# A change to a kernel

A Trainium2 kernel in Tile for eight cores. Each change is traced through the code before it is run; then its result is given, and at the end why.

## The inputs

From the reference program:

~~~python
D_MODEL = 1024
BATCH = 1
SEQ = 2048
DEPTH = 1
D_MIX = D_MODEL
D_GLA = D_MIX // 2
D_CONV = D_MIX - D_GLA
GLA_HEADS = 4
GLA_DV = D_GLA // GLA_HEADS
GLA_DK = GLA_DV // 2
GLA_DQK = GLA_HEADS * GLA_DK
GLA_LOWRANK = 16
GATE_NORMALIZER = 16.0
CHUNK = 64
CONF_KERNEL = 31
CONF_GROUPS = 4
FFN_HIDDEN = 2816
FFN_KERNEL = 3
N_MOD = 6
EPS = 1e-6
SPLITS = (GLA_DQK, 2 * GLA_DQK, 2 * GLA_DQK + D_GLA, 2 * GLA_DQK + 2 * D_GLA,
          2 * GLA_DQK + 2 * D_GLA + GLA_LOWRANK)
IN_COLS = 2 * GLA_DQK + 2 * D_GLA + GLA_LOWRANK + 2 * D_CONV
kernel_name = "hymba_gla_conformer_convffn_adaln"
_drawn_inputs = setup_float32
def setup_float32(seed: int = 0) -> dict:
    key = jax.random.key(0)
    ks = jax.random.split(key, 22)
    def nrm(k, shape, scale):
        return jax.random.normal(k, shape, jnp.float32) * scale
    F2 = 2 * FFN_HIDDEN
    return {
        "x": nrm(ks[0], (BATCH, SEQ, D_MODEL), 1.0),
        "c": nrm(ks[1], (BATCH, D_MODEL), 1.0),
        "ada_w": nrm(ks[2], (DEPTH, D_MODEL, N_MOD * D_MODEL), D_MODEL ** -0.5),
        "ada_b": nrm(ks[3], (DEPTH, N_MOD * D_MODEL), 0.02),
        "norm1_g": 1.0 + nrm(ks[4], (DEPTH, D_MODEL), 0.02),
        "w_in": nrm(ks[5], (DEPTH, D_MODEL, IN_COLS), D_MODEL ** -0.5),
        "w_alpha": nrm(ks[6], (DEPTH, GLA_LOWRANK, GLA_DQK), GLA_LOWRANK ** -0.5),
        "b_alpha": nrm(ks[7], (DEPTH, GLA_DQK), 0.1),
        "gla_norm_g": 1.0 + nrm(ks[8], (DEPTH, GLA_DV), 0.02),
        "conf_dw_w": nrm(ks[9], (DEPTH, CONF_KERNEL, D_CONV), CONF_KERNEL ** -0.5),
        "conf_dw_b": nrm(ks[10], (DEPTH, D_CONV), 0.02),
        "conf_gn_g": 1.0 + nrm(ks[11], (DEPTH, D_CONV), 0.02),
        "conf_gn_b": nrm(ks[12], (DEPTH, D_CONV), 0.02),
        "conf_pw_w": nrm(ks[13], (DEPTH, D_CONV, D_CONV), D_CONV ** -0.5),
        "conf_pw_b": nrm(ks[14], (DEPTH, D_CONV), 0.02),
        "w_out": nrm(ks[15], (DEPTH, D_MIX, D_MODEL), D_MIX ** -0.5),
        "norm2_g": 1.0 + nrm(ks[16], (DEPTH, D_MODEL), 0.02),
        "w_up": nrm(ks[17], (DEPTH, D_MODEL, F2), D_MODEL ** -0.5),
        "ffn_dw_w": nrm(ks[18], (DEPTH, FFN_KERNEL, F2), FFN_KERNEL ** -0.5),
        "ffn_dw_b": nrm(ks[19], (DEPTH, F2), 0.02),
        "w_down": nrm(ks[20], (DEPTH, FFN_HIDDEN, D_MODEL), FFN_HIDDEN ** -0.5),
        "final_g": 1.0 + nrm(ks[21], (D_MODEL,), 0.02),
    }
def setup_float32(seed=0):
    import zlib
    import numpy as np
    out = dict(_drawn_inputs(seed))
    spreads = {}
    factors = {'norm1_g': 3.88,
     'gla_norm_g': 7.395,
     'conf_dw_b': 27.143,
     'conf_gn_g': 64.0,
     'conf_gn_b': 64.0,
     'conf_pw_b': 57.264,
     'norm2_g': 13.232,
     'ffn_dw_b': 14.087,
     'final_g': 7.694}
    for name, (base, spread) in spreads.items():
        noise = np.random.default_rng([zlib.crc32(name.encode()), seed]).standard_normal(out[name].shape)
        drawn = base * np.exp(spread * noise) if base else spread * noise
        out[name] = __import__('jax').numpy.asarray(drawn.astype(out[name].dtype))
    for name, factor in factors.items():
        out[name] = (out[name] * factor).astype(out[name].dtype)
    return out
def setup_inputs():
    return {k: jnp.asarray(v).astype(jnp.bfloat16) for k, v in setup_float32(0).items()}
~~~

## The kernel

This version passes the check below. Parts that the changes do not touch are left out, as marked.

~~~python
import concourse.bass as bass
from concourse import mybir
from concourse.kernels.custom_comms.operand import get_peer_info
from concourse.libnrt import ArmIdentity
from concourse.masks import make_identity
BF = mybir.dt.bfloat16
F32 = mybir.dt.float32
AF = mybir.ActivationFunctionType
OP = mybir.AluOpType
P = 128
EPS = 1e-6
NT = 288
# ... lines 13 to 16 left out
def kernel(tc, ins, outs):
    nc = tc.nc
    out = outs[0]
    x = ins["x"][0]
    V, A, G, T, S = nc.vector, nc.scalar, nc.gpsimd, nc.tensor, nc.sync
# ... lines 22 to 25 left out
    with ExitStack() as es:
        wp = es.enter_context(tc.sbuf_pool(name="wp", bufs=1))
        lp = es.enter_context(tc.sbuf_pool(name="lp", bufs=1))
        ps = es.enter_context(tc.psum_pool(name="ps", bufs=6))
        mid = tc.sbuf_pool(name="mid", bufs=1)
        mp = mid.__enter__()
        es.enter_context(tc.manual_schedule(engines={ET.PE, ET.Activation, ET.SP, ET.DVE, ET.Pool}))
        def bank(name, shape=None, dtype=F32):
            return ps.tile(shape or [P, 512], dtype, tag="bank", name=name)
        def abank(name, shape=None, dtype=F32):
            return ps.tile(shape or [P, 512], dtype, tag="abank", bufs=2, name=name)
        ev1 = lp.tile([P, 8, 2], F32, name="ev1")
        ev2 = lp.tile([P, 8, 4], F32, name="ev2")
        ev3 = mp.tile([P, 8, 256], BF, name="ev3")
        ev0 = mp.tile([P, 8, 2], F32, name="ev0")
        ev4 = lp.tile([P, 8, 16], BF, name="ev4")
        kp_ = lambda v: v.rearrange("(k p) -> k p", p=P)
        R1 = lp.tile([20, P], BF, name="R1")
        w_in = ins["w_in"][0].rearrange("(k p) f -> p k f", p=P)
        ada = ins["ada_w"][0].rearrange("(k p) f -> p k f", p=P)
        ada1 = wp.tile([P, 8, 256], BF, tag="wup", bufs=6, name="ada1")
        xo = mp.tile([P, 2, 1024], BF, tag="a4", name="xo")
        xh = mp.tile([HALO, 1024], BF, name="xh")
        wal = lp.tile([P, 8, 32], BF, name="wal")
        walpha = lp.tile([P, 256], BF, name="walpha")
        G.memset(wal[:], 0.0)
        G.memset(walpha[:], 0.0)
        A.dma_start(out=R1[0:8, :], in_=kp_(ins["c"][0]))
        A.preload_act_table_set("silu_and_others")
        A.dma_start(out=R1[8:16, :], in_=kp_(ins["norm1_g"][0]))
        A.dma_start(out=R1[18:20, :], in_=kp_(ins["b_alpha"][0]))
        S.dma_start(out=xo[:, 0, :], in_=x[bass.ds(pid * 256, P), :])
        S.dma_start(out=ada1[:], in_=ada[:, :, bass.ds(pid * 256, 256)])
        S.dma_start(out=R1[16:18, :], in_=kp_(ins["ada_b"][0, bass.ds(pid * 256, 256)]))
        hrow = ((pid + 7) % 8) * 256 + 224
        S.dma_start(out=xh[:], in_=x[bass.ds(hrow, HALO), :])
# ... lines 62 to 67 stand in the diff
        for nm, n in (("norm2_g", 8), ("gla_norm_g", 1), ("conf_dw_b", 4), ("conf_gn_g", 4),
                      ("conf_gn_b", 4), ("conf_pw_b", 4), ("ffn_dw_b", 44)):
            small.append((R2[r0:r0 + n, :], kp_(ins[nm][0])))
            r0 += n
        fdw = ins["ffn_dw_w"][0].rearrange("t (k p) -> t k p", p=P)
        small.append((R2[69:113, :], fdw[2]))
        small.append((R2[113:121, :], kp_(ins["final_g"])))
        R3 = lp.tile([92, P], BF, name="R3")
        small.append((R3[88:92, :], kp_(ins["ada_b"][0, bass.ds(pid * 512 + 2048, 512)])))
        small.append((R3[0:88, :], fdw[0:2].rearrange("t k p -> (t k) p")))
        Q = lp.tile([P, 4, 32], BF, name="Q")
        cw = ins["conf_dw_w"][0]
        for m in range(8):
            n = 4 if m < 7 else 3
            small.insert(0, (Q[16 * m:16 * m + 16, 0:n, :], cw[4 * m:4 * m + n, :].rearrange("s (g c) -> g s c", c=32)))
        small.reverse()
        def smalls(n):
            for _ in range(min(n, len(small))):
                d, sr = small.pop()
                S.dma_start(out=d, in_=sr)
        sync = mybir.DependencyInfo(mybir.DependencyClass.Sync, mybir.DependencyReason.DATA)
        issued = []
        queue = []
        wu = []
        for j in range(2):
            t = wp.tile([P, 8, 2, 256], BF, tag=f"t{2 + j}", name=f"wu{j}")
            queue.append((t[:, :, 1, :], w_in[:, :, 2064 + 256 * j:2064 + 256 * j + 256]))
            queue.append((t[:, :, 0, :], w_in[:, :, 1552 + 256 * j:1552 + 256 * j + 256]))
            wu.append(t)
        wv = wp.tile([P, 8, 512], BF, tag="t1", name="wv")
        for j in range(2):
            queue.append((wv[:, :, 256 * j:256 * j + 256], w_in[:, :, 512 + 256 * j:768 + 256 * j]))
        ada2 = wp.tile([P, 8, 512], BF, tag="wup", bufs=6, name="ada2")
        for j in range(2):
            queue.append((ada2[:, :, 256 * j:256 * j + 256], ada[:, :, bass.ds(pid * 512 + 2048 + 256 * j, 256)]))
        wg = wp.tile([P, 8, 512], BF, tag="t4", name="wg")
        for j in range(2):
            queue.append((wg[:, :, 256 * j:256 * j + 256], w_in[:, :, 1024 + 256 * j:1280 + 256 * j]))
        wpw = wp.tile([P, 4, 512], BF, tag="t5", name="wpw")
        queue.append((wpw[:], ins["conf_pw_w"][0].rearrange("(k p) f -> p k f", p=P)))
        wo = wp.tile([P, 8, 1024], BF, tag="wo", name="wo")
        wosrc = ins["w_out"][0].rearrange("(k p) f -> p k f", p=P)
        for j in (2, 3, 0, 1):
            queue.append((wo[:, 2 * j:2 * j + 2, :], wosrc[:, 2 * j:2 * j + 2, :]))
        wusrc = ins["w_up"][0].rearrange("(k p) f -> p k f", p=P)
        wdsrc = ins["w_down"][0].rearrange("(k p) f -> p k f", p=P)
        wup, wd = [], []
        def need_up(j):
            t = wp.tile([P, 8, 2, 256], BF, tag="wup", bufs=6, name=f"wup{j}")
            queue.append((t[:, :, 0, :], wusrc[:, :, 256 * j:256 * j + 256]))
            queue.append((t[:, :, 1, :], wusrc[:, :, 2816 + 256 * j:2816 + 256 * j + 256]))
            wup.append(t)
        def need_down(j):
            n = 4 if j < 5 else 2
            t = wp.tile([P, n, 1024], BF, tag=f"t{j}", name=f"wd{j}")
            for hf in range(n // 2):
                queue.append((t[:, 2 * hf:2 * hf + 2, :], wdsrc[:, 4 * j + 2 * hf:4 * j + 2 * hf + 2, :]))
            wd.append(t)
        def bulk(n, after=None, ahead=3):
            for _ in range(n):
                dst, src = queue.pop(0)
                ld = S.dma_start(out=dst, in_=src)
                if after is not None:
                    tc.add_manual_dep(ld.ins, after.ins.name, sync, reason="order of loads")
                elif len(issued) >= ahead:
                    tc.add_manual_dep(ld.ins, issued[-ahead].ins.name, sync, reason="order of loads")
                issued.append(ld)
        ident = lp.tile([P, P], BF, name="ident")
        make_identity(nc, ident[:])
        G.memset(Q[:], 0.0)
        warm = lp.tile([P, 256], BF, name="warm")
        V.memset(warm[:], 0.0)
        onesf = lp.tile([P, 256], F32, name="onesf")
        nhalf = lp.tile([P, 3], F32, name="nhalf")
# ... lines 142 to 144 left out
        ones = lp.tile([P, P], BF, name="ones")
        V.memset(ones[:], 1.0 / 128.0)
        epsb = lp.tile([P, 1], F32, name="epsb")
        V.memset(epsb[:], EPS)
        tab = lp.tile([P, 32], F32, name="tab")
# ... lines 150 to 153 left out
        rmask = lp.tile([P, 8], F32, name="rmask")
        V.tensor_copy(rmask[:], tab[:, bass.ds(8 - vpid, 8)])
        onehot = lp.tile([P, 8], F32, name="onehot")
        V.tensor_copy(onehot[:], tab[:, bass.ds(24 - vpid, 8)])
        V.memset(onesf[:], 1.0)
        cent = lp.tile([P, P], BF, name="cent")
        V.tensor_scalar(cent[:], ident[:], -1.0 / 128.0, None, op0=OP.add)
        D4 = lp.tile([P, 32], BF, name="D4")
        for s in range(4):
            V.tensor_copy(D4[32 * s:32 * s + 32, :], ident[32 * s:32 * s + 32, 32 * s:32 * s + 32])
        with tc.collective(replica_groups=GROUPS, shared_outs=[ev0[:], ev1[:], ev2[:], ev3[:], ev4[:]], sems=5) as cc:
            def transpose_rows(R, n, name):
                pt = bank(name + "p", [P, 128], BF)
                T.transpose(pt[:, 0:n], R[0:n, :], ident[0:n, 0:n])
                return pt
            rp = bank("rp", [P, 128], BF)
            wb = bank("wb", [P, 264])
            def warmup(n):
                for _ in range(n):
                    T.matmul(wb[:, 0:256], lhsT=ident[:], rhs=warm[:], start=True, stop=True, skip_group_check=True)
            T.transpose(rp[:, 64:72], R1[0:8, :], ident[0:8, 0:8])
            warmup(8)
            cact = lp.tile([P, 8], BF, name="cact")
# ... lines 177 to 180 left out
            xT = lp.tile([P, 8, 256], BF, name="xT")
            def stat(t):
                n = P if t < 2 else HALO
                src = xo[:, t, :] if t < 2 else xh[:]
                A.activation(junk[0:n, :], src, AF.Square, accum_out=ss[0:n, t:t + 1])
            def scale(t):
                n = P if t < 2 else HALO
                c = slice(t, t + 1)
                V.tensor_scalar(rst[0:n, c], ss[0:n, c], 1.0 / 1024.0, EPS, op0=OP.mult, op1=OP.add)
                G.tensor_tensor(rst[0:n, c], rst[0:n, c], nhalf[0:n, c], op=OP.pow)
            def diag(t):
                n = P if t < 2 else HALO
                c = slice(t, t + 1)
                V.tensor_scalar(DH[0:n, t, 0:n], ident[0:n, 0:n], rst[0:n, c], None, op0=OP.mult)
            def raw(t):
                pt = abank("xtp", [P, 8, P], BF)
                for k in range(8):
                    T.transpose(pt[:, k, :], xo[:, t, k * P:(k + 1) * P], ident[:])
                return pt
            pt0 = raw(0)
            stat(0)
# ... lines 202 to 208 stand in the diff
                for k in range(8):
                    T.matmul(m1p[:, j:j + 1], lhsT=ada1[:, k, j * P:(j + 1) * P], rhs=cact[:, k:k + 1],
                             start=(k == 0), stop=(k == 7), skip_group_check=True)
            T.transpose(rp[:, 0:20], R1[0:20, :], ident[0:20, 0:20])
            c1 = lp.tile([P, 12], F32, name="c1")
            V.tensor_copy(c1[:], rp[:, 8:20])
            m1 = lp.tile([P, 2], F32, name="m1")
# ... lines 216 to 221 stand in the diff
            pt1 = raw(1)
            stat(1)
            scale(1)
# ... lines 225 to 231 stand in the diff
            for q in range(4):
                S.dma_start(out=walpha[32 * q:32 * q + 16, :], in_=ins["w_alpha"][0])
            for _ in range(6):
# ... lines 235 to 241 stand in the diff
                             rhs=DH[:, t, :], start=True, stop=True, skip_group_check=True)
                else:
                    T.matmul(xns[k][:, 0:HALO], lhsT=xh[:, k * P:(k + 1) * P], rhs=DH[0:HALO, 2, 0:HALO],
                             start=True, stop=True, skip_group_check=True)
            def fill(k, n):
# ... lines 247 to 263 stand in the diff
            nbal = lp.tile([P, 2], F32, name="nbal")
            V.tensor_scalar(nbal[:], c1[:, 10:12], -1.0, None, op0=OP.mult)
            hT = mp.tile([P, 8, NT], BF, tag="hT", name="hT")
            for k in range(8):
                if k % 2:
                    A.activation(hT[:, k, :], xns[k][:, 0:NT], AF.Identity, bias=ev1f[:, k:k + 1], scale=a1[:, k:k + 1])
                else:
                    V.tensor_scalar(hT[:, k, :], xns[k][:, 0:NT], a1[:, k:k + 1], ev1f[:, k:k + 1], op0=OP.mult, op1=OP.add)
            own = slice(HALO, NT)
            cmask = lp.tile([P, P], BF, name="cmask")
            G.memset(cmask[:], 1.0)
            G.affine_select(out=cmask[:], in_=cmask[:], compare_op=OP.is_ge, fill=0.0, base=0, pattern=[[1, P]],
                            channel_multiplier=-1)
            G.memset(cmask[0:64, 64:128], 0.0)
            def proj(pt_ap, w, cols, tok):
                for k in range(8):
                    T.matmul(pt_ap, lhsT=w[:, k, cols], rhs=hT[:, k, tok], start=(k == 0), stop=(k == 7))
            kp = abank("kp", [P, 2, 256])
            for k in range(8):
                for j in range(2):
                    T.matmul(kp[:, j, :], lhsT=wqk[:, k, 256 + j * P:384 + j * P], rhs=hT[:, k, own],
                             start=(k == 0 and j == 0), stop=(k == 7), skip_group_check=True)
            alp = bank("alp", [P, 256])
            for kk in range(2):
                for q in range(4):
                    T.matmul(alp[32 * q:32 * q + 32, :], lhsT=wal[:, 4 * kk + q, :], rhs=hT[:, 4 * kk + q, own],
                             start=(kk == 0), stop=(kk == 1), tile_position=(0, 32 * q), skip_group_check=True)
            alr = mp.tile([P, 256], BF, tag="alr", name="alr")
            A.copy(alr[:], alp[:])
            lg = bank("lg", [P, 2, 256])
            qpp = abank("qpp", [P, 2, 256])
            proj(qpp[:, 0, :], wqk, slice(0, P), own)
            for j in range(2):
                T.matmul(lg[:, j, :], lhsT=walpha[:, j * P:(j + 1) * P], rhs=alr[:], start=True, stop=True)
            proj(qpp[:, 1, :], wqk, slice(P, 2 * P), own)
            sp = mp.tile([P, 2, 256], F32, tag="sp", name="sp")
            GF = mp.tile([P, 2, 256], F32, name="GF")
            for j in range(2):
                A.activation(sp[:, j, :], lg[:, j, :], AF.Softplus, bias=nbal[:, j:j + 1], scale=-1.0)
                V.tensor_tensor_scan(GF[:, j, :], onesf[:], sp[:, j, :], 0.0, op0=OP.mult, op1=OP.add)
# ... lines 304 to 307 left out
            V.tensor_tensor(D1[:], GF8, ref.to_broadcast([P, 8, 64]), op=OP.subtract)
            snd0 = mp.tile([P, 2], F32, name="snd0")
            G.tensor_copy(snd0[:].unsqueeze(2), GF[:, :, 255:256])
            inc0 = cc.remote_dma_broadcast_einops(ev0[:], snd0[:], remote_sem=cc.sems[4], repeat="R p f -> S p R f")
# ... lines 312 to 314 left out
            G.memset(prev[:], 0.0)
            GF4 = GF[:].rearrange("p j (c t) -> p j c t", t=64)
            G.tensor_copy(prev[:, :, 1:4], GF4[:, :, 0:3, 63])
            prv = prev[:].rearrange("p j c -> p (j c)").unsqueeze(2)
            smv = [sm[:, i, :].unsqueeze(2) for i in range(4)]
            G.tensor_tensor(smv[0], ref, prv, op=OP.subtract)
            G.tensor_copy(smv[1], ref)
            G.tensor_tensor(smv[2], last, ref, op=OP.subtract)
            G.tensor_tensor(smv[3], last, prv, op=OP.subtract)
# ... lines 324 to 334 left out
            bc = lambda i: sme[:, i, :].unsqueeze(2).to_broadcast([P, 8, 64])
# ... lines 336 to 339 left out
            def uproj(ct):
                gp = bank("gp", [P, NT])
# ... lines 342 to 366 left out
            WC = mp.tile([P, 8, 16, 32], BF, tag="WC", name="WC")
# ... lines 368 to 478 left out
            inc3 = cc.remote_dma_broadcast_einops(ev3[:], snd[:], remote_sem=cc.sems[2], repeat="R p f -> S p R f")
# ... lines 480 to 488 left out
            inc2 = cc.remote_dma_broadcast_einops(ev2[:], m2[:], remote_sem=cc.sems[1], repeat="R p f -> S p R f")
# ... lines 490 to 494 left out
            gt1, sh2, sc2, gt2 = ev2f[:, 0:8], ev2f[:, 8:16], ev2f[:, 16:24], ev2f[:, 24:32]
            bulk(4, ahead=2)
            scT = mp.tile([P, 2, 2, 2, P], BF, tag="scT", name="scT")
            for par in range(2):
# ... lines 499 to 505 left out
                V.tensor_tensor(scT[:, par].rearrange("p j t i -> p (j t) i"), sc[:].rearrange("p j t i -> p (j t) i"),
                                cmask[:].unsqueeze(1).to_broadcast([P, 4, P]), op=OP.mult)
# ... lines 508 to 516 left out
            def gate(j, par):
                if par == 0:
                    gps[j] = bank("gp2", [P, 2, 256])
                h = 2 * j + par
                proj(gps[j][:, par, :], wg, slice(h * P, (h + 1) * P), own)
                if par:
                    V.tensor_copy(sg[:, j], gps[j][:])
            oT = [abank("oT0", [P, 2, 256]), abank("oT1", [P, 2, 256])]
            Sb = mp.tile([P, 2, P], BF, tag="alr", name="Sb")
            def o_intra():
                for par in range(2):
                    for j in range(2):
                        h = 2 * j + par
                        for t in range(2):
                            T.matmul(oT[par][:, j, t * P:(t + 1) * P], lhsT=vv[:, t, h * P:(h + 1) * P],
                                     rhs=scT[:, par, j, t, :], start=(j == 0 and t == 0), stop=False,
                                     skip_group_check=True)
            def o_local():
                for par in range(2):
                    rows = slice(64 * par, 64 * par + 64)
                    for j in range(2):
                        for c in range(1, 4):
                            T.matmul(oT[par][:, j, 64 * c:64 * c + 64], lhsT=Lb[rows, j, c - 1, :],
                                     rhs=qe[rows, j, 64 * c:64 * c + 64], start=False, stop=False,
                                     tile_position=(64 * par, 0), skip_group_check=True)
            def combine():
                sbp = bank("sbp", [P, 2, P])
                for j in range(2):
                    for r in range(7):
                        T.matmul(sbp[:, j, :], lhsT=dg[:, j, r, :], rhs=ev3[:, r, j * P:(j + 1) * P],
                                 start=(j == 0 and r == 0), stop=(r == 6), skip_group_check=True)
                V.tensor_copy(Sb[:], sbp[:])
            def o_prior():
                for par in range(2):
                    rows = slice(64 * par, 64 * par + 64)
                    for j in range(2):
                        T.matmul(oT[par][:, j, :], lhsT=Sb[rows, j, :], rhs=qi[rows, j, :], start=False, stop=(j == 1),
                                 tile_position=(64 * par, 0), skip_group_check=True)
# ... lines 555 to 568 left out
            yT = mp.tile([P, 8, 256], BF, tag="b4", name="yT")
            pps = [bank("pp", [P, 2, 256]) for _ in range(2)]
            for k in range(4):
                for co in range(4):
                    T.matmul(pps[co // 2][:, co % 2, :], lhsT=wpw[:, k, co * P:(co + 1) * P], rhs=su[:, k, :],
                             start=(k == 0 and co % 2 == 0), stop=(k == 3), skip_group_check=True)
                if k == 0:
                    o_prior()
            osq = [mp.tile([P, 512], BF, tag=f"e{par}", name="sqq") for par in range(2)]
            oTf = [oT[par][:].rearrange("p a b -> p (a b)") for par in range(2)]
            V.tensor_copy(osq[0][:], oTf[0])
            V.tensor_tensor(osq[0][:], osq[0][:], osq[0][:], op=OP.mult)
            A.activation(osq[1][:], oTf[1], AF.Square)
            A.preload_act_table_set("natural_log_exp_and_others")
# ... lines 583 to 591 stand in the diff
            for par in range(2):
                T.matmul(vaos[par][:], lhsT=ones[:], rhs=osq[par][:], start=True, stop=True)
            lno = [mp.tile([P, 512], F32, tag="ln", bufs=2, name="lno") for _ in range(2)]
            for par in range(2):
                A.activation(lno[par][:], vaos[par][:], AF.Ln, bias=epsb[:])
            for par in range(2):
                A.activation(lno[par][:], lno[par][:], AF.Exp, scale=-0.5)
                on = mp.tile([P, 2, 256], BF, tag="cn", bufs=2, name="on")
                V.scalar_tensor_tensor(on[:].rearrange("p a b -> p (a b)"), oTf[par], glag, lno[par][:],
                                       op0=OP.mult, op1=OP.mult)
                yv = yT[:, 0:4, :].rearrange("p (j a) t -> p j a t", a=2)[:, :, par, :]
                V.tensor_tensor(yv, on[:], sg[:, :, par, :], op=OP.mult)
            for j in range(6):
                need_up(j)
                if j % 2:
                    need_down(j // 2)
            bulk(len(queue))
            x1T = lp.tile([P, 8, 256], BF, name="x1T")
# ... lines 610 to 679 stand in the diff
            V.tensor_reduce(hsum[:], hsel[:].rearrange("p r f -> p f r"), axis=mybir.AxisListType.X, op=OP.add)
            V.tensor_copy(h2T[:, :, 0:2], hsum[:].rearrange("p (a b) -> p a b", b=2))
        mid.__exit__(None, None, None)
        fp = es.enter_context(tc.sbuf_pool(name="fp", bufs=1, reuse_waits="tile"))
# ... lines 684 to 692 stand in the diff
                need_down(j // 2)
# ... lines 694 to 722 stand in the diff
                        w = wup[i // 2]
                        for k in range(8):
                            T.matmul(z[:], lhsT=w[:, k, gv, (i % 2) * P:(i % 2 + 1) * P], rhs=h2T[:, k, :],
                                     start=(k == 0), stop=(k == 7))
                    f = i + 22 * gv
                    za = fp.tile([P, 256], BF, tag="za", bufs=4, name="za")
                    A.activation(za[:], z[:, 2:258], AF.Identity, bias=fb[:, f:f + 1], scale=fw2[:, f:f + 1])
                    zb = fp.tile([P, 256], BF, tag="zb", bufs=4, name="zb")
                    V.scalar_tensor_tensor(zb[:], z[:, 1:257], fw1[:, f:f + 1], za[:], op0=OP.mult, op1=OP.add)
                    zc = fp.tile([P, 256], BF, tag="zc", bufs=4, name="zc")
                    V.scalar_tensor_tensor(zc[:], z[:, 0:256], fw0[:, f:f + 1], zb[:], op0=OP.mult, op1=OP.add)
                    zs.append(zc)
                sz = fp.tile([P, 256], BF, tag="sz", bufs=3, name="sz")
                if i > 0:
                    A.activation(psz[0][:], psz[1][:], AF.Silu)
                    product()
# ... lines 739 to 745 stand in the diff
            product()
            A.preload_act_table_set("natural_log_exp_and_others")
            LO, NP = (0, 128, 208), (128, 80, 48)
            rows = out[0].rearrange("(r q) d -> q r d", q=256)
            ov = [rows[LO[t]:LO[t] + NP[t]] for t in range(3)]
            HS = [slice(0, 512), slice(512, 1024)]
            PARTS = (4, 4, 4)
            BASE = (0, 4, 8)
            def deliver(t, o):
                n = PARTS[t]
                w = 1024 // n
                for arm in tc.SwitchCoreId([ET.Pool, ET.SP], n=128):
                    rank = arm.logical % 8
                    home = where[arm.logical - rank]
                    if rank:
                        to = get_peer_info(arm.pa, home)
                        for i in range(n):
                            cs = slice(i * w % 512, i * w % 512 + w)
                            cc.remote_dma(ev[t][i * w // 512][:, rank, cs], o[:, i * w:i * w + w],
                                          remote_sem=cc.sems[BASE[t] + i], pid=to.peer_pid,
                                          routing_id=to.peer_routing_id, dma_engine_mask=to.peer_dma_mask)
                    else:
                        S.dma_start(out=ov[t][:, 0, :], in_=o[:])
                        if t == 0:
                            cc.wait_entry_barrier(synchronizes=[e[:] for p_ in ev5 for e in p_])
                        inc = sum(bin(get_peer_info(where[arm.logical + q], home).peer_dma_mask).count("1")
                                  for q in range(1, 8))
                        for i in range(n):
                            cs = slice(i * w % 512, i * w % 512 + w)
# ... lines 775 to 806 stand in the diff
                    for n, d in enumerate(ds):
                        T.matmul(st[t, g][:, n, :], lhsT=wd[hid // 4][:, hid % 4, d * P:(d + 1) * P], rhs=gT[:, hid, tok],
                                 start=(hid == 0 and n == 0), stop=(hid == 21), skip_group_check=True)
            def piece_residual(t, g):
                tok = slice(LO[t], LO[t] + NP[t])
# ... lines 812 to 822 stand in the diff
                        V.scalar_tensor_tensor(xq[:, d, :], st[t, g][:, n, :], gt2[:, d:d + 1], x1T[:, d, tok],
                                               op0=OP.mult, op1=OP.add)
                A.activation(qq[:, a, :], xq[:, a, :], AF.Square)
                V.tensor_tensor(xw[:, a, :], xq[:, a, :], fgT[:, a].unsqueeze(2).to_broadcast([P, len(ds), NP[t]]), op=OP.mult)
            def piece_sum(t, g):
                _, qq, xw = st[t]
# ... lines 829 to 837 stand in the diff
                r = fp.tile([NP[t], 1], F32, name=f"r{t}")
                A.activation(r[:], st[t, "s"][:], AF.Ln, bias=epsb[0:NP[t], :], scale=0.125)
                A.activation(r[:], r[:], AF.Exp, scale=-0.5)
                o = fp.tile([NP[t], 1024], BF, name=f"o{t}")
                w = 1024 // PARTS[t]
                for i in range(0, 512, w):
                    V.tensor_scalar(o[:, i:i + w], xt[0][:, i:i + w], r[:], None, op0=OP.mult)
                    A.activation(o[:, 512 + i:512 + i + w], xt[1][:, i:i + w], AF.Copy, scale=r[:])
                deliver(t, o)
            for i in range(17, 20):
                down(0, i)
            piece_down(1, 0, range(1))
# ... lines 850 to 857 stand in the diff
            piece_down(2, 0, range(9))
            piece_sum(1, 0)
            piece_sum(1, 1)
            piece_finish(1)
            piece_down(2, 0, range(9, 22))
            piece_residual(2, 0)
            piece_down(2, 1, range(22))
            piece_sum(2, 0)
            piece_residual(2, 1)
            piece_sum(2, 1)
            piece_finish(2)
~~~

## The check

Each version is built for the chip and then run in the instruction-level simulator with its race detector on. The run must end, and the outputs must be finite and agree with the reference within bounds. A version can fail by a data race, a semaphore race, a deadlock, NaN or inf, wrong values, a read of memory that it has not written, or a refusal by the build. The simulator fills memory that was never written with NaN and refuses most reads of bytes that still belong to an earlier tile. Tile gives a tile its slot at its first write; tiles of one tag take their slots in the order in which the code first writes them, while other ready work may be reordered; a deadlock over slots is found when the kernel is built.

## Change 1, to the kernel above

~~~diff
--- before.py
+++ after.py
@@ -62,6 +62,7 @@
         S.dma_start(out=xo[:, 1, :], in_=x[bass.ds(pid * 256 + P, P), :])
         S.dma_start(out=wal[:, :, 0:16], in_=w_in[:, :, 1536:1552])
         wqk = wp.tile([P, 8, 512], BF, tag="t0", name="wqk")
+        S.dma_start(out=wqk[:, 0:4, 256:512], in_=w_in[:, 0:4, 256:512])
         R2 = lp.tile([121, P], BF, name="R2")
         small = []
         r0 = 0
@@ -202,7 +203,6 @@
             scale(0)
             A.copy(xT[:, 0:4, 0:P], pt0[:, 0:4, :])
             diag(0)
-            V.tensor_copy(xT[:, 4:8, 0:P], pt0[:, 4:8, :])
             warmup(3)
             m1p = wb[:, 256:258]
             for j in range(2):
@@ -216,6 +216,7 @@
             m1i = V.tensor_tensor(m1[:], m1p, c1[:, 8:10], op=OP.add)
             inc1 = cc.remote_dma_broadcast_einops(ev1[:], m1[:], remote_sem=cc.sems[0], repeat="R p f -> S p R f")
             cc.wait_inc(cc.sems[0], inc1, acquire=[ev1[:]])
+            V.tensor_copy(xT[:, 4:8, 0:P], pt0[:, 4:8, :])
             stat(2)
             scale(2)
             diag(2)
@@ -225,7 +226,7 @@
             V.tensor_copy(xT[:, 0:4, P:2 * P], pt1[:, 0:4, :])
             diag(1)
             V.tensor_copy(xT[:, 4:8, P:2 * P], pt1[:, 4:8, :])
-            queue.insert(0, (wqk[:, :, 256:512], w_in[:, :, 256:512]))
+            queue.insert(0, (wqk[:, 4:8, 256:512], w_in[:, 4:8, 256:512]))
             bulk(1, after=m1i)
             queue.insert(0, (wqk[:, :, 0:256], w_in[:, :, 0:256]))
             bulk(1)
@@ -235,7 +236,7 @@
                 bulk(1)
                 smalls(3)
             smalls(30)
-            xns = [(bank if k > 1 else abank)("xnp") for k in range(8)]
+            xns = [(bank if k < 6 else abank)("xnp") for k in range(8)]
             def xnorm(k, t):
                 if t < 2:
                     T.matmul(xns[k][:, HALO + t * P:HALO + (t + 1) * P], lhsT=xo[:, t, k * P:(k + 1) * P],
@@ -247,17 +248,16 @@
                 for _ in range(n):
                     T.matmul(xns[k][:, NT:512], lhsT=ident[:], rhs=warm[:, 0:512 - NT], start=True, stop=True,
                              skip_group_check=True)
-            for k in (2, 3, 4, 5, 6, 7):
-                xnorm(k, 0)
-            for k in (2, 3, 4, 5, 6, 7):
-                xnorm(k, 2)
-            fill(7, 3)
-            for k in (0, 1):
-                xnorm(k, 0)
-                xnorm(k, 2)
-            for k in range(8):
+            for t in (0, 2):
+                for k in range(6):
+                    xnorm(k, t)
+            fill(5, 3)
+            for k in range(6):
                 xnorm(k, 1)
-            fill(7, 4)
+            for k in (6, 7):
+                for t in (0, 2, 1):
+                    xnorm(k, t)
+            fill(7, 1)
             ev1f = ev1[:].rearrange("p r f -> p (r f)")
             a1 = lp.tile([P, 8], F32, name="a1")
             V.scalar_tensor_tensor(a1[:], ev1f[:, 8:16], 1.0, c1[:, 0:8], op0=OP.add, op1=OP.mult)
@@ -583,9 +583,6 @@
             for co in range(4):
                 src = pps[co // 2][:, co % 2, :]
                 V.tensor_scalar(yT[:, 4 + co, :], src, pwb[:, co:co + 1], None, op0=OP.add)
-            gt2b = lp.tile([P, 1024], BF, name="gt2b")
-            gt2c = mp.tile([P, 8, P], BF, tag="WC", name="gt2c")
-            G.tensor_copy(gt2c[:], gt2.unsqueeze(2).to_broadcast([P, 8, P]))
             a2 = lp.tile([P, 8], F32, name="a2")
             V.scalar_tensor_tensor(a2[:], sc2, 1.0, n2g, op0=OP.add, op1=OP.mult)
             vaos = [bank("vao") for _ in range(2)]
@@ -610,70 +607,102 @@
             x1q = mp.tile([P, 8, 256], BF, tag="a4", name="x1q")
             yp = [bank(f"yp{d}", [P, 2, 256]) for d in range(4)]
             msp = bank("msp", [P, 256])
-            gb = bank("gb", [P, 1024], BF)
-            def yproj(d, ks):
+            def yproj(d, ks, tok):
                 for k in ks:
-                    T.matmul(yp[d // 2][:, d % 2, :], lhsT=wo[:, k, d * P:(d + 1) * P], rhs=yT[:, k, :],
+                    T.matmul(yp[d // 2][:, d % 2, tok], lhsT=wo[:, k, d * P:(d + 1) * P], rhs=yT[:, k, tok],
                              start=(d % 2 == 0 and k == 4), stop=(k == 3), skip_group_check=True)
-            def mean_square(d):
-                T.matmul(msp[:], lhsT=ones[:], rhs=x1q[:, order[d], :], start=(d == 0), stop=(d == 7))
             for k in range(4, 8):
                 for d in range(8):
-                    yproj(d, (k,))
+                    yproj(d, (k,), slice(0, 256))
             order = (0, 2, 4, 6, 1, 3, 5, 7)
-            for n, d in enumerate(order):
-                yproj(d, range(0, 4))
-                V.scalar_tensor_tensor(x1T[:, d, :], yp[d // 2][:, d % 2, :], gt1[:, d:d + 1], xT[:, d, :],
-                                       op0=OP.mult, op1=OP.add)
-                A.activation(x1q[:, d, :], x1T[:, d, :], AF.Square)
-            xp = abank("x1p", [P, 1024], BF)
-            def x1_transpose(ds):
-                for d in ds:
-                    T.transpose(xp[:, d * P:(d + 1) * P], x1T[:, d, 0:P], ident[:])
-            for n in range(6):
-                mean_square(n)
-            x1_transpose(order[:3])
-            mean_square(6)
-            x1_transpose(order[3:4])
-            mean_square(7)
-            x1_transpose(order[4:8])
-            for e in range(8):
-                T.transpose(gb[:, e * P:(e + 1) * P], gt2c[:, e, :], ident[:])
+            forder = (0, 2, 4, 6, 1, 3, 5, 7)
+            TH = (slice(0, P), slice(P, 2 * P))
             ln2 = mp.tile([P, 256], F32, tag="ln", bufs=2, name="ln2")
-            A.activation(ln2[:], msp[:], AF.Ln, bias=epsb[:], scale=0.125)
             rs2 = mp.tile([P, 256], BF, tag="alr", name="rs2")
-            A.activation(rs2[:], ln2[:], AF.Exp, scale=-0.5)
             h2T = lp.tile([P, 8, 258], BF, name="h2T")
             hm = mp.tile([P, 8, 256], BF, tag="hT", name="hm")
             hl = lp.tile([P, 8, 2], BF, name="hl")
             hlf = lp.tile([P, 8, 2], F32, name="hlf")
-            def h2(d):
-                V.tensor_tensor(hm[:, d, :], x1T[:, d, :], rs2[:], op=OP.mult)
+            def out_proj(d, h):
+                tok = TH[h]
+                yproj(d, range(0, 4), tok)
+                V.scalar_tensor_tensor(x1T[:, d, tok], yp[d // 2][:, d % 2, tok], gt1[:, d:d + 1], xT[:, d, tok],
+                                       op0=OP.mult, op1=OP.add)
+            def square(d, h):
+                A.activation(x1q[:, d, TH[h]], x1T[:, d, TH[h]], AF.Square)
+            def mean_square(h):
+                for n, d in enumerate(order):
+                    T.matmul(msp[:, TH[h]], lhsT=ones[:], rhs=x1q[:, d, TH[h]], start=(n == 0), stop=(n == 7),
+                             skip_group_check=True)
+            def rstd2(h):
+                A.activation(ln2[:, TH[h]], msp[:, TH[h]], AF.Ln, bias=epsb[:], scale=0.125)
+                A.activation(rs2[:, TH[h]], ln2[:, TH[h]], AF.Exp, scale=-0.5)
+            def h2m(d, h):
+                V.tensor_tensor(hm[:, d, TH[h]], x1T[:, d, TH[h]], rs2[:, TH[h]], op=OP.mult)
+            def h2a(d, h):
+                dst = h2T[:, d, 2 + P * h:2 + P * h + P]
                 if d % 2:
-                    A.activation(h2T[:, d, 2:258], hm[:, d, :], AF.Identity, bias=sh2[:, d:d + 1], scale=a2[:, d:d + 1])
+                    A.activation(dst, hm[:, d, TH[h]], AF.Identity, bias=sh2[:, d:d + 1], scale=a2[:, d:d + 1])
                 else:
-                    V.tensor_scalar(h2T[:, d, 2:258], hm[:, d, :], a2[:, d:d + 1], sh2[:, d:d + 1], op0=OP.mult, op1=OP.add)
-            V.tensor_tensor(hm[:, 1, :], x1T[:, 1, :], rs2[:], op=OP.mult)
-            A.activation(h2T[:, 1, 2:258], hm[:, 1, :], AF.Identity, bias=sh2[:, 1:2], scale=a2[:, 1:2])
-            h2(0)
+                    V.tensor_scalar(dst, hm[:, d, TH[h]], a2[:, d:d + 1], sh2[:, d:d + 1], op0=OP.mult, op1=OP.add)
+            pre = []
+            def pre_up(h, k, n):
+                i, gv = n // 2, n % 2
+                T.matmul(pre[n][:, 2 + P * h:2 + P * h + P], lhsT=wup[i // 2][:, k, gv, (i % 2) * P:(i % 2 + 1) * P],
+                         rhs=h2T[:, k, 2 + P * h:2 + P * h + P], start=(k == 0 and h == 0), stop=(k == 7),
+                         skip_group_check=True)
+            for d in order:
+                out_proj(d, 0)
+                square(d, 0)
+            for n in range(3):
+                out_proj(order[n], 1)
+                square(order[n], 1)
+            mean_square(0)
+            rstd2(0)
+            for n in range(3, 8):
+                out_proj(order[n], 1)
+                if n == 5:
+                    h2m(0, 0)
+                if n == 6:
+                    h2a(0, 0)
+                square(order[n], 1)
+            for d in (2, 1, 4, 3, 6, 5, 7):
+                h2m(d, 0)
+                if d % 2 == 0:
+                    h2a(d, 0)
+            h2a(1, 0)
+            h2a(3, 0)
+            for n in range(5):
+                pre.append(bank("z", [P, 258]))
+            for m, k in enumerate(forder):
+                if m == 2:
+                    mean_square(1)
+                for n in range(5):
+                    pre_up(0, k, n)
+            rstd2(1)
+            h2a(5, 0)
+            h2a(7, 0)
+            h2m(0, 1)
             V.tensor_tensor(hlf[:], x1T[:, :, 254:256], rs2[:, 254:256].unsqueeze(1).to_broadcast([P, 8, 2]), op=OP.mult)
+            h2a(0, 1)
             V.tensor_tensor(hlf[:], hlf[:], a2[:].unsqueeze(2).to_broadcast([P, 8, 2]), op=OP.mult)
+            h2m(2, 1)
             V.tensor_tensor(hl[:], hlf[:], sh2.unsqueeze(2).to_broadcast([P, 8, 2]), op=OP.add)
             inc4 = cc.remote_dma_broadcast_einops(ev4[:], hl[:].rearrange("p a b -> p (a b)"), remote_sem=cc.sems[3],
                                                   repeat="R p f -> S p R f")
             cc.wait_inc(cc.sems[3], inc4, acquire=[ev4[:]])
-            for d in (3, 2, 5, 4, 7, 6):
-                h2(d)
-            A.copy(gt2b[:], gb[:])
+            h2a(2, 1)
+            for d in (1, 4, 3, 6, 5, 7):
+                h2m(d, 1)
+                h2a(d, 1)
             A.preload_act_table_set("silu_and_others")
-            pre = []
-            for n in range(4):
-                pre.append(bank("z", [P, 258]))
+            for k in forder:
+                for n in range(5):
+                    pre_up(1, k, n)
+            pre.append(bank("z", [P, 258]))
             for k in range(8):
-                for n in range(4):
-                    i, gv = n // 2, n % 2
-                    T.matmul(pre[n][:, 2:258], lhsT=wup[i // 2][:, k, gv, (i % 2) * P:(i % 2 + 1) * P], rhs=h2T[:, k, 2:258],
-                             start=(k == 0), stop=(k == 7), skip_group_check=True)
+                for h in range(2):
+                    pre_up(h, k, 5)
             hsel = lp.tile([P, 8, 16], F32, name="hsel")
             V.tensor_tensor(hsel[:], ev4[:], onehot[:].unsqueeze(2).to_broadcast([P, 8, 16]), op=OP.mult)
             hsum = lp.tile([P, 16], F32, name="hsum")
@@ -684,9 +713,6 @@
         ev5 = [[fp.tile([P, 8, 512], BF, name=f"ev5_{t}{h}") for h in range(2)] for t in range(2)]
         ev = [[e[:] for e in ev5[0]], [e[0:80] for e in ev5[1]], [e[80:128] for e in ev5[1]]]
         gT = fp.tile([P, 22, 256], BF, name="gT")
-        x1k = fp.tile([P, 1024], BF, name="x1k")
-        fgb = fp.tile([P, 1024], BF, name="fgb")
-        S.dma_start(out=fgb[:], in_=ins["final_g"][:].partition_broadcast(P))
         for j in range(6, 11):
             need_up(j)
             if j % 2:
@@ -694,29 +720,24 @@
         need_down(5)
         bulk(len(queue))
         with tc.collective(replica_groups=GROUPS, shared_outs=[e[:] for p_ in ev5 for e in p_], sems=12) as cc:
-            for n in range(4):
+            for n in range(6):
                 i, gv = n // 2, n % 2
                 for k in range(8):
                     T.matmul(pre[n][:, 0:2], lhsT=wup[i // 2][:, k, gv, (i % 2) * P:(i % 2 + 1) * P], rhs=h2T[:, k, 0:2],
                              start=False, stop=(k == 7), skip_group_check=True)
             dp = {}
-            def down_half(t, hid, hh):
-                T.matmul(dp[t][hh][:], lhsT=gT[:, hid, t * P:(t + 1) * P],
-                         rhs=wd[hid // 4][:, hid % 4, hh * 512:(hh + 1) * 512],
-                         start=(hid == 0), stop=(hid == 21))
             def down(t, hid):
-                down_half(t, hid, 0)
-                down_half(t, hid, 1)
+                for d in range(8):
+                    T.matmul(dp[t][d // 4][:, d % 4, :], lhsT=wd[hid // 4][:, hid % 4, d * P:(d + 1) * P],
+                             rhs=gT[:, hid, 0:P], start=(hid == 0 and d % 4 == 0), stop=(hid == 21), skip_group_check=True)
             pend = []
-            V.tensor_copy(x1k[:, 0:512], xp[:, 0:512])
-            A.copy(x1k[:, 512:1024], xp[:, 512:1024])
             def product():
                 i, sz, zc = pend.pop(0)
                 G.tensor_tensor(gT[:, i, :], sz[:], zc[:], op=OP.mult)
             for i in range(22):
                 zs = []
                 for gv in range(2):
-                    if i < 2:
+                    if i < 3:
                         z = pre[2 * i + gv]
                     else:
                         z = bank("z", [P, 258])
@@ -739,7 +760,7 @@
                 psz = (sz, zs[0])
                 pend.append((i, sz, zs[1]))
                 if i == 3:
-                    dp[0] = [abank("d00"), abank("d01")]
+                    dp[0] = [abank("d00", [P, 4, P]), abank("d01", [P, 4, P])]
                 if i >= 5:
                     down(0, i - 5)
             A.activation(psz[0][:], psz[1][:], AF.Silu)
@@ -775,32 +796,11 @@
                             src = ev[t][i * w // 512][:, :, cs]
                             cc.wait_inc(cc.sems[BASE[t] + i], inc, acquire=[src])
                             S.dma_start(out=ov[t][:, 1:8, i * w:i * w + w], in_=src[:, 1:8, :])
-            def first():
-                x2 = fp.tile([P, 1024], BF, name="x2")
-                s2 = fp.tile([P, 2], F32, name="s2")
-                xg = fp.tile([P, 1024], BF, name="xg")
-                tms = [fp.tile([P, 512], BF, tag="tm", bufs=2, name="tm") for _ in range(2)]
-                jk = fp.tile([P, 512], BF, name="jk")
-                r = fp.tile([P, 1], F32, name="r0")
-                for hh in range(2):
-                    V.tensor_tensor(tms[hh][:], dp[0][hh][:], gt2b[:, HS[hh]], op=OP.mult)
-                for hh in range(2):
-                    V.tensor_tensor(x2[:, HS[hh]], tms[hh][:], x1k[:, HS[hh]], op=OP.add)
-                    A.activation(jk[:], x2[:, HS[hh]], AF.Square, accum_out=s2[:, hh:hh + 1])
-                V.tensor_tensor(xg[:, HS[0]], x2[:, HS[0]], fgb[:, HS[0]], op=OP.mult)
-                V.tensor_scalar(r[:], s2[:, 0:1], 1.0 / 1024.0, EPS, op0=OP.mult, op1=OP.add)
-                V.tensor_tensor(xg[:, HS[1]], x2[:, HS[1]], fgb[:, HS[1]], op=OP.mult)
-                A.activation(r[:], s2[:, 1:2], AF.Ln, bias=r[:], scale=1.0 / 1024.0)
-                A.activation(r[:], r[:], AF.Exp, scale=-0.5)
-                o = fp.tile([P, 1024], BF, name="o0")
-                for hh in range(2):
-                    V.tensor_scalar(o[:, HS[hh]], xg[:, HS[hh]], r[:], None, op0=OP.mult)
-                deliver(0, o)
-            DG = (range(0, 6), range(6, 8))
-            st = {}
+            DG = {0: (range(0, 4), range(4, 8)), 1: (range(0, 6), range(6, 8)), 2: (range(0, 6), range(6, 8))}
+            st = {(0, 0): dp[0][0], (0, 1): dp[0][1]}
             def piece_down(t, g, hids):
                 tok = slice(LO[t], LO[t] + NP[t])
-                ds = DG[g]
+                ds = DG[t][g]
                 if (t, g) not in st:
                     st[t, g] = bank("dq", [P, len(ds), NP[t]])
                 for hid in hids:
@@ -812,11 +812,16 @@
                 if g == 0:
                     st[t] = [fp.tile([P, 8, NP[t]], BF, name=f"{nm}q{t}") for nm in ("x", "s", "w")]
                 xq, qq, xw = st[t]
-                ds = DG[g]
+                ds = DG[t][g]
                 a = slice(ds[0], ds[-1] + 1)
                 if g == 0:
                     tq = fp.tile([P, len(ds), NP[t]], BF, name=f"tq{t}")
                     V.tensor_tensor(tq[:], st[t, g][:], gt2[:, a].unsqueeze(2).to_broadcast([P, len(ds), NP[t]]), op=OP.mult)
+                    V.tensor_tensor(xq[:, a, :], tq[:], x1T[:, a, tok], op=OP.add)
+                elif t == 0:
+                    tq = fp.tile([P, len(ds), NP[t]], BF, name="tq3")
+                    for n, d in enumerate(ds):
+                        A.activation(tq[:, n, :], st[t, g][:, n, :], AF.Copy, scale=gt2[:, d:d + 1])
                     V.tensor_tensor(xq[:, a, :], tq[:], x1T[:, a, tok], op=OP.add)
                 else:
                     for n, d in enumerate(ds):
@@ -829,9 +834,9 @@
                 if g == 0:
                     st[t, "s"] = bank("sp2", [NP[t], 1])
                     st[t, "x"] = [bank("xt", [NP[t], 512], BF) for _ in range(2)]
-                for d in DG[g]:
+                for d in DG[t][g]:
                     T.matmul(st[t, "s"][:], lhsT=qq[:, d, :], rhs=ones[:, 0:1], start=(d == 0), stop=(d == 7))
-                for d in DG[g]:
+                for d in DG[t][g]:
                     T.transpose(st[t, "x"][d // 4][:, (d % 4) * P:(d % 4 + 1) * P], xw[:, d, :], ident[:])
             def piece_finish(t):
                 xt = st[t, "x"]
@@ -850,8 +855,13 @@
             down(0, 20)
             piece_down(1, 0, range(1, 3))
             down(0, 21)
-            first()
-            piece_down(1, 0, range(3, 22))
+            piece_residual(0, 0)
+            piece_residual(0, 1)
+            piece_down(1, 0, range(3, 12))
+            piece_sum(0, 0)
+            piece_sum(0, 1)
+            piece_finish(0)
+            piece_down(1, 0, range(12, 22))
             piece_residual(1, 0)
             piece_down(1, 1, range(22))
             piece_residual(1, 1)
~~~

### Trace

1. The hunks in order:
   - An early load of `wqk[:, 0:4, 256:512]` (tag `t0`); the later queued load shrinks to `4:8`.
   - The copy `xT[:, 4:8, 0:P]` from `pt0` (tag `abank`) moves behind `cc.wait_inc(cc.sems[0], ...)`.
   - `xns` takes `bank` for k 0 to 5 and `abank` for 6 and 7, with a new `xnorm`/`fill` order.
   - `gt2b`, `gt2c` (tag `WC`), `gb`, `xp`, `x1k` and `fgb` go.
   - The output projection, mean square, `rs2`, `hm`, `h2T` and the first up projections are split into token halves; `pre` grows from 4 to 6 banks.
   - `dp` becomes two `[P, 4, P]` tiles with tokens in the free dimension.
   - `first()` goes; piece 0 uses `piece_residual`, `piece_sum` and `piece_finish`; `DG` is keyed by t.

2. `wqk`: the early load writes k 0 to 3, columns 256:512. `queue.insert(0, (wqk[:, 4:8, 256:512], ...))` writes k 4 to 7, and the next insert writes columns 0:256 for all k. The union is the whole `[P, 8, 512]` tile, before `kp` and `qpp` read it. `w_in` is defined before the new line. Closed.

3. Does holding `pt0` longer block a slot? The order on `abank` is `pt0`, `pt1`, `xns[6]`, `xns[7]`, `kp`, `qpp`. `xns[6]` needs the DVE copy of `pt0`, which now stands behind `m1i` and the collective wait in the text, and neither needs `xns`. `xns[7]` needs the copies of `pt1`, also earlier in the text. `kp` then needs the DVE read of `xns[6]` or the ACT read of `xns[7]`, and neither needs a later matmul. The slots turn over.

4. `xnorm` matmuls each use `start=True, stop=True`, one per column range (32:160, 0:32, 160:288). The Trainium skill on PSUM says such a start clears the bits of the whole bank but not its data. No range accumulates, so `fill(5,3)` into 288:512 between them is harmless. All 288 columns of all eight tiles are written before `hT` reads them.

5. `yp`: the first loop runs k = 4..7 with d = 0..7 over all 256 tokens. The start falls at k = 4 on even d, so d = 0 clears bank 0 and d = 1 overwrites clear bits. `out_proj(d, h)` then adds k = 0..3 into 128 columns without a start. The reads of one half and the writes of the other share banks, but Tile orders same-bank accesses of two engines. For example, `out_proj(1, 0)` writes bank 0 after the DVE read of d = 0. PE waits only on earlier DVE reads, so no cycle forms.

6. `msp`: `mean_square(0)` starts at n = 0 and adds eight products in 0:128; `mean_square(1)` starts again and clears bits only. The first half is finished by then, and its data stay. `rstd2(0)` stands before `mean_square(1)` in the text. The first-half squares all precede `mean_square(0)`; the second-half squares precede `mean_square(1)`. Closed.

7. Bank count at `pre`: `msp` plus `z0` to `z4` make six, once the four `yp` tiles are read by the last `out_proj(order[n], 1)`. The sixth `z` is first written after `rstd2(1)`, whose `Ln` ends the use of `msp`. The six slots suffice.

8. Are all first-half rows of `h2T` written before `pre_up(0, k, n)` reads them? The writer is `dst = h2T[:, d, 2 + P * h:2 + P * h + P]` in `h2a`. By hand, for h = 0:
   - `if n == 6: h2a(0, 0)` writes d = 0.
   - The loop over `(2, 1, 4, 3, 6, 5, 7)` calls `h2m` for each but `h2a` only under `if d % 2 == 0`, so it writes d = 2, 4, 6.
   - `h2a(1, 0)` and `h2a(3, 0)` write d = 1, 3.

   At this point rows 0, 1, 2, 3, 4 and 6 hold columns 2:130. Rows 5 and 7 hold nothing.

9. The reading loop follows: `for m, k in enumerate(forder)` with `forder = (0, 2, 4, 6, 1, 3, 5, 7)`.
   - First trip: m = 0, k = 0, five matmuls with `rhs=h2T[:, 0, 2:130]`, written.
   - Middle: m = 4, k = 1, written.
   - m = 6: k = 5, `rhs=h2T[:, 5, 2:130]`, not yet written.
   - Last: m = 7, k = 7, not yet written.

   Only after the loop come `rstd2(1)`, `h2a(5, 0)` and `h2a(7, 0)`.

10. Could dependencies make the PE wait for those two writes? Tile derives its edges from the order in which instructions are traced. The read of row 5 is traced first, so `h2a(5, 0)` becomes a write after a read: ACT waits for PE, not the reverse. That orders the pair, so no race is left between them, but in the wrong direction. `manual_schedule` lists the engines; nothing printed gives PE an edge to a later instruction.

11. Could another line have filled those bytes? `h2T` is created in this block as `lp.tile([P, 8, 258], BF, name="h2T")`, with its own name in a one-buffer pool that stays open. The only other printed writes are `h2a(d, 1)` into 130:258 and the copy into 0:2. No memset of it appears, and the tile is created after the rows before it are all traced, so the left-out lines above cannot name it. Bytes 2:130 of rows 5 and 7 are therefore unwritten at the read, on every schedule.

12. The consequence: ten matmuls read unwritten SBUF, which the simulator holds as NaN. The products are added into `pre[0]` to `pre[4]`, and would go through `za` and `gT` into all outputs if the run went on. `pre[5]` reads after the two writes and is sound.

13. Remaining places. The second half writes all rows: `h2a(0, 1)`, `h2a(2, 1)`, then 1, 4, 3, 6, 5, 7, before `pre_up(1, ...)`. The starts are right: the bank clears at k = 0, h = 0, and columns 0:2 later meet clear bits. The six `pre` tiles match `if i < 3`.

14. `dp`: two banks of 4 x 128 fp32 = 2048 bytes, started at d = 0 and d = 4 for hid = 0. `st` aliases them as `(0, 0)` and `(0, 1)`, and `DG[0]` splits at four. `A.activation(..., AF.Copy, scale=gt2[:, d:d + 1])` reads PSUM and writes SBUF, legal for ScalarE. `sp2` and two `xt` banks for t = 0 fit beside the `dq` tiles. `ev2` lies in `lp`, so `gt2` survives the exit of `mid`.

15. Weighing: the only fault found is the read of `h2T` rows 5 and 7 before `h2a(5, 0)` and `h2a(7, 0)`, and it is certain. It shows first as a read of memory never written; NaN in `pre` is its consequence. The forecast is a failure by that read, with NaN as the nearest other name.

Verdict before the run: it reads memory that it has not written, or goes out of bounds (chance of passing: 4 in 100).

### Result

The version read memory that it had not written, or went out of bounds.

~~~text
concourse.bass_interp.WorkerFailure: Worker process crashed during simulation: 1 (exit code 1), 2 (exit code 1), 3 (exit code 1), 4 (exit code 1), 5 (exit code 1), 6 (exit code 1), 7 (exit code 1), 8 (exit code 1)
Worker 1 raised RuntimeError: Attempt to read data for sbuf tensor h2T_1062 (id: 118) accessed memory that's uninitialized
(The other workers' errors are in this exception's `raised`, and on stderr.)
~~~

## Trying a fix

Step 9 of the trace found this fault: the uninitialized sbuf tensor h2T_1062 in Worker 1's message is `h2T`, whose rows 5 and 7 `pre_up(0, k, n)` reads too early. Both `h2a` calls must precede that loop; their `hm` inputs already do.

~~~diff
--- before.py
+++ after.py
@@ -673,4 +673,6 @@
             h2a(1, 0)
             h2a(3, 0)
+            h2a(5, 0)
+            h2a(7, 0)
             for n in range(5):
                 pre.append(bank("z", [P, 258]))
@@ -681,6 +683,4 @@
                     pre_up(0, k, n)
             rstd2(1)
-            h2a(5, 0)
-            h2a(7, 0)
             h2m(0, 1)
             V.tensor_tensor(hlf[:], x1T[:, :, 254:256], rs2[:, 254:256].unsqueeze(1).to_broadcast([P, 8, 2]), op=OP.mult)
~~~

All eight rows then hold columns 2:130 before `pre_up(0, ...)` reads them. The moved calls need only `hm`, `a2` and `sh2`, so no cycle arises with `mean_square(1)` or the `msp` slot, and no tile is added. The risk left is a second fault that the early crash hid, in the piece 0 path or the left-out lines. The trace found none, so a pass is likely. Chance of passing: 88 in 100.

The patched version passed the check.

The run confirms that moving the two `h2a` calls cures the read; the patched version was not run on a chip. It adds no surplus wait, keeps the token halves and gives up no part of the change. The try's "must precede that loop" is too strong: `h2a(5, 0)` need only precede the trip with k = 5, at m = 6, and `h2a(7, 0)` the trip with k = 7, at m = 7, so inside the loop is another place.

## Why change 1 failed

The rule comes from the order of the code together with the stated check: dependencies follow traced order, so in straight code a core's own write can be a read's producer only if it is traced before that read. Before the change, `h2(d)` and the separate lines for d = 1 wrote columns 2:258 of all eight rows before any up projection was traced.

A chip would be harmed too: the matmuls would multiply whatever bytes lay there into `pre[0]` to `pre[4]` (not run).

The trace in hindsight. The forecast was right. Steps 8 to 11 decided it: the list of written rows, the trip at m = 6, the direction of the dependency and the absence of another writer. The count in step 12, "ten matmuls read unwritten SBUF", holds: two rows times five banks. The words "into all outputs" in step 12 are false: only columns 2:130 of `pre[0]` to `pre[4]` would be NaN, and the three taps `z[:, 2:258]`, `z[:, 1:257]` and `z[:, 0:256]` carry them to tokens 0 to 129 of a core's 256, so tokens 130 to 255 would stay clean.

Step 11 excludes a left-out writer soundly, since the tile is created inside a printed block. The result settles that the read, not NaN, is met first. The patched version keeps the bank starts, `dp` aliasing and piece 0 code that steps 5, 7, 13 and 14 closed, and it passed.

To carry over. When a change moves the writes of a tile relative to its reads, for example by splitting producer and consumer into halves, list for each trip of the consuming loop the rows written before it, and compare them with the row that the trip reads, through the last trip.
